# A change to a kernel

A Trainium2 kernel in Tile. Each change is traced through the code before it is run; then its result is given, and at the end why.

## The inputs

From the reference program:

~~~python
D_MODEL = 1024
BATCH = 1
SEQ = 1024
DEPTH = 1
N_META = 16
BLOCK = 128
PAD = BLOCK - N_META
WINDOW = 128
A_HEADS = 8
A_KV_HEADS = 2
A_HEAD_DIM = 64
B_HEADS = 8
B_HEAD_DIM = 64
B_Q_RANK = 256
B_KV_RANK = 128
IDX_HEADS = 4
IDX_DIM = 64
TOPK_MAX = 256
N_BUCKETS = 32
MAX_DISTANCE = 128
TOTAL_HEADS = A_HEADS + B_HEADS
D_FF = -(-8 * D_MODEL // (3 * 256)) * 256
EPS = 1e-6
NEG = -1e30
IN_WIDTHS = (A_HEADS * A_HEAD_DIM, A_KV_HEADS * A_HEAD_DIM, A_KV_HEADS * A_HEAD_DIM,
             B_Q_RANK, B_KV_RANK, IDX_HEADS * IDX_DIM, IDX_DIM, IDX_HEADS, 2 * D_MODEL)
IN_SPLITS = tuple(sum(IN_WIDTHS[:i + 1]) for i in range(len(IN_WIDTHS) - 1))
D_IN = sum(IN_WIDTHS)
kernel_name = "hybrid_gated_swa_sink_dsa_mla_block"
_drawn_inputs = setup_inputs
def setup_inputs(seed: int = 0) -> dict:
    key = jax.random.key(seed)
    ks = jax.random.split(key, 24)
    f32 = jnp.float32
    def dense(k, shape, fan_in):
        return jax.random.normal(k, shape, f32) * (fan_in ** -0.5)
    def gain(k, shape):
        return 1.0 + 0.05 * jax.random.normal(k, shape, f32)
    return {
        "x": jax.random.normal(ks[0], (BATCH, SEQ, D_MODEL), f32),
        "meta_tokens": jax.random.normal(ks[1], (N_META, D_MODEL), f32),
        "attn_norm_g": gain(ks[2], (DEPTH, D_MODEL)),
        "w_in": dense(ks[3], (DEPTH, D_MODEL, D_IN), D_MODEL),
        "b_gates": 0.02 * jax.random.normal(ks[4], (DEPTH, 2 * D_MODEL), f32),
        "q_norm_g": gain(ks[5], (DEPTH, B_Q_RANK)),
        "kv_norm_g": gain(ks[6], (DEPTH, B_KV_RANK)),
        "w_uq": dense(ks[7], (DEPTH, B_Q_RANK, B_HEADS * B_HEAD_DIM), B_Q_RANK),
        "w_uk": dense(ks[8], (DEPTH, B_KV_RANK, B_HEADS, B_HEAD_DIM), B_KV_RANK),
        "w_uv": dense(ks[9], (DEPTH, B_KV_RANK, B_HEADS, B_HEAD_DIM), B_KV_RANK),
        "idx_k_ln_g": gain(ks[10], (DEPTH, IDX_DIM)),
        "idx_k_ln_b": 0.02 * jax.random.normal(ks[11], (DEPTH, IDX_DIM), f32),
        "sinks": 0.5 * jax.random.normal(ks[12], (DEPTH, A_HEADS), f32),
        "rel_bias": 0.2 * jax.random.normal(ks[13], (N_BUCKETS, TOTAL_HEADS), f32),
        "w_branch_a": dense(ks[14], (DEPTH, A_HEADS * A_HEAD_DIM, D_MODEL), A_HEADS * A_HEAD_DIM),
        "w_branch_b": dense(ks[15], (DEPTH, B_HEADS * B_HEAD_DIM, D_MODEL), B_HEADS * B_HEAD_DIM),
        "w_out": dense(ks[16], (DEPTH, D_MODEL, D_MODEL), D_MODEL),
        "ffn_norm_g": gain(ks[17], (DEPTH, D_MODEL)),
        "w_ffn_gate": dense(ks[18], (DEPTH, D_MODEL, D_FF), D_MODEL),
        "w_ffn_up": dense(ks[19], (DEPTH, D_MODEL, D_FF), D_MODEL),
        "w_ffn_down": dense(ks[20], (DEPTH, D_FF, D_MODEL), D_FF),
        "final_norm_g": gain(ks[21], (D_MODEL,)),
    }
def setup_inputs(seed=0):
    import zlib
    import numpy as np
    out = dict(_drawn_inputs(seed))
    spreads = {}
    factors = {'attn_norm_g': 3.31,
     'b_gates': 8.0,
     'q_norm_g': 8.0,
     'kv_norm_g': 7.14,
     'idx_k_ln_g': 5.895,
     'idx_k_ln_b': 8.0,
     'sinks': 64.0,
     'rel_bias': 2.898,
     'ffn_norm_g': 6.502}
    for name, (base, spread) in spreads.items():
        noise = np.random.default_rng([zlib.crc32(name.encode()), seed]).standard_normal(out[name].shape)
        drawn = base * np.exp(spread * noise) if base else spread * noise
        out[name] = jnp.asarray(drawn.astype(out[name].dtype))
    for name, factor in factors.items():
        out[name] = (out[name] * factor).astype(out[name].dtype)
    return out
~~~

## The kernel

This version passes the check below. Parts that the changes do not touch are left out, as marked.

~~~python
from contextlib import ExitStack
import numpy as np
import concourse.bass as bass
from concourse import mybir
from concourse.masks import make_identity
F32 = mybir.dt.float32
F32R = mybir.dt.float32r
BF = mybir.dt.bfloat16
I32 = mybir.dt.int32
AF = mybir.ActivationFunctionType
ALU = mybir.AluOpType
AX = mybir.AxisListType
PSUM = bass.MemoryType.PSUM
DRAM = bass.MemoryType.DRAM
P = 128
D = 1024
KC = D // P
T = 1024
NB = T // P
NM = 16
C = NM + T
# ... lines 22 to 26 left out
EPS = 1e-6
NBUCK = 32
NT = 383
UNIT = 1024
# ... lines 31 to 33 left out
def width(j):
    return NM + P * (j + 1)
def pieces(n):
# ... lines 37 to 39 left out
        out.append(step)
        n -= step
    out.append(n)
    out = out[::-1]
    res, at = [], 0
    for s in out:
# ... lines 46 to 66 stand in the diff
        nc = self.nc
        if scale is None:
            nc.scalar.copy(hi, ps)
        else:
            nc.scalar.activation(hi, ps, AF.Copy, scale=scale)
        if lo_pool:
            nc.gpsimd.tensor_sub(lo, ps, hi.bitcast(F32))
        elif scale is None:
            nc.vector.tensor_sub(lo, ps, hi.bitcast(F32))
        else:
            nc.vector.scalar_tensor_tensor(lo, ps, scale, hi.bitcast(F32), op0=ALU.mult, op1=ALU.subtract)
    def spread(self, ps, hi, lo, scale):
        nc = self.nc
        hv = hi.rearrange("p (m e) q -> p m e q", e=2)
        lv = lo.rearrange("p (m e) q -> p m e q", e=2)
# ... lines 82 to 117 stand in the diff
        return out
    def mm3(self, ps, terms, start=True, stop=True):
        nc = self.nc
        n = len(terms)
        for i, (lh, ll, rh, rl) in enumerate(terms):
            nc.tensor.matmul(ps, lh, rh, start=start and i == 0, stop=False)
            nc.tensor.matmul(ps, lh, rl, start=False, stop=False)
            nc.tensor.matmul(ps, ll, rh, start=False, stop=stop and i == n - 1)
    def rsqrt(self, pool, v, n, tag):
        nc = self.nc
        y = pool.tile([P, n], F32, name=f"{tag}_y", tag=f"{tag}_y", bufs=1)
        a = pool.tile([P, n], F32, name=f"{tag}_a", tag=f"{tag}_a", bufs=1)
        yi = y.bitcast(I32)
        nc.vector.tensor_scalar(yi, v.bitcast(I32), 1, None, op0=ALU.logical_shift_right)
        nc.vector.tensor_scalar(yi, yi, -1.0, float(0x5F3759DF), op0=ALU.mult, op1=ALU.add)
        for _ in range(3):
            nc.vector.tensor_mul(a, y, y)
            nc.vector.scalar_tensor_tensor(a, a, -0.5, v, op0=ALU.mult, op1=ALU.mult)
            nc.vector.scalar_tensor_tensor(y, a, 1.5, y, op0=ALU.add, op1=ALU.mult)
        return y
    def run(self):
        self.phase1()
        self.phase_b()
        self.phase_mix()
        self.phase_ffn()
    def setup(self, tmp):
        nc, I, const = self.nc, self.I, self.const
# ... lines 145 to 151 left out
        self.zero = const.tile([P, 1], F32, name="zero")
        nc.vector.memset(self.zero, 0.0)
        raw = tmp.tile([rows, P], F32, name="vraw")
        at = 0
# ... lines 156 to 160 left out
        for k, name in enumerate(("idx_k_ln_g", "idx_k_ln_b")):
            for o in range(2):
                nc.scalar.dma_start(ln[k:k + 1, 64 * o:64 * o + 64], I[name])
        nc.scalar.dma_start(self.sink, I["sinks"].to_broadcast([P, 8]))
        pt = self.tp.tile([P, 512], F32, name="tp", tag="tp")
        nc.tensor.transpose(pt[:, :rows], raw, self.ident[:rows, :rows])
        nc.vector.tensor_copy(self.vec, pt[:, :rows])
        pt = self.tp.tile([P, 512], F32, name="tp", tag="tp")
# ... lines 169 to 171 left out
        nc.vector.tensor_scalar(self.vec[:, g:g + 16], self.vec[:, g:g + 16], 0.5, None, op0=ALU.mult)
        g = self.col["q_norm_g"]
        nc.vector.tensor_scalar(self.vec[:, g:g + 2], self.vec[:, g:g + 2], 0.125, None, op0=ALU.mult)
    def bias_tables(self, tmp):
        nc, I = self.nc, self.I
        self.bias_dram = [self.dr.tile([P, 8, NT], F32, name=f"bias_dram{k}") for k in range(2)]
        hot = tmp.tile([NBUCK, 2, NT], F32, name="hot")
# ... lines 179 to 196 stand in the diff
        self.nc.sync.dma_start(dst, skew)
    def phase1(self):
        nc, I = self.nc, self.I
        self.bqkv_dram = self.dr.tile([P, NB + 1, 384], F32, name="bqkv_dram")
        self.gate_dram = self.dr.tile([16, P, T], F32, name="gate_dram")
        self.oa_dram = self.dr.tile([P, 4, T], F32, name="oa_dram")
# ... lines 203 to 212 stand in the diff
            self.scores = [None] + [scp.tile([P, width(j)], F32, name=f"score{j}") for j in range(1, NB)]
# ... lines 214 to 232 stand in the diff
        self.xtiles = {}
        for b in (0, 1, 2, 3, NB, 4, 5, 6, 7):
            n = NM if b == NB else P
            t = self.xtiles[b] = xp.tile([n, D], F32, name=f"x{b}")
            nc.sync.dma_start(t, I["meta_tokens"] if b == NB else I["x"][0][P * b:P * b + P, :])
    def norm_x(self, xp):
        nc, I = self.nc, self.I
        gcol = self.col["attn_norm_g"]
        tiles = self.xtiles
        st = [xp.tile([P, 5], F32, name=f"ss{h}") for h in range(2)]
# ... lines 243 to 245 left out
        for half in range(2):
            blocks = list(range(4 * half, 4 * half + 4)) + ([NB] if half == 0 else [])
            ss = st[half]
# ... lines 249 to 256 left out
            for k in range(KC):
                pt = self.tp.tile([P, 512], F32, name="tp", tag="tp")
                for i in range(4):
                    nc.tensor.transpose(pt[:, P * i:P * i + P], tiles[4 * half + i][:, P * k:P * k + P], self.ident)
                cols = slice(NM + 512 * half, NM + 512 * half + 512)
                self.split(pt, self.xt_hi[:, k, cols], self.xt_lo[:, k, cols], scale=self.vec[:, gcol + k:gcol + k + 1])
            if half == 0:
                pt = self.tp.tile([P, 512], F32, name="tp", tag="tp")
                for k in range(KC):
                    nc.tensor.transpose(pt[:, NM * k:NM * k + NM], tiles[NB][:, P * k:P * k + P], self.ident[:NM, :NM])
                mv = xp.tile([P, KC, NM], F32, name="mv")
                nc.vector.tensor_mul(mv, pt[:, :P].rearrange("p (k t) -> p k t", k=KC),
                                     self.vec[:, gcol:gcol + KC].unsqueeze(2).to_broadcast([P, KC, NM]))
                self.split(mv, self.xt_hi[:, :, :NM], self.xt_lo[:, :, :NM])
    def tok(self, b):
        return slice(0, NM) if b == NB else slice(NM + P * b, NM + P * b + P)
    def x_terms(self, b, w, wcols):
        c = self.tok(b)
        return [(self.xt_hi[:, k, c], self.xt_lo[:, k, c], w[k][0][:, wcols], w[k][1][:, wcols]) for k in range(KC)]
    def win(self, lo, n):
# ... lines 277 to 283 stand in the diff
        iq = ip.tile([P, NB, 256], F32, name="iq")
        for b in [NB] + list(range(NB)):
            n = NM if b == NB else P
            ps = self.mm.tile([P, 512], F32, name="ps", tag="ps")
            lo = 68 if b == NB else 0
            self.mm3(ps[:n, lo:324], self.x_terms(b, w, slice(lo, 324)))
# ... lines 290 to 292 left out
            nc.vector.tensor_scalar(iw[:, b, :], ps[:, 320:324], 1.0 / 16, None, op0=ALU.mult)
            if b == 0:
                continue
            nc.scalar.copy(iq[:, b, :], ps[:, :256])
        NBP = NB + 1
        mu = ip.tile([P, NBP], F32, name="mu")
# ... lines 299 to 305 stand in the diff
        nc.vector.tensor_scalar(var, var, 1.0 / 64, EPS, op0=ALU.mult, op1=ALU.add)
        r = self.rsqrt(ip, var, NBP, "rk")
        ikd = ip.tile([P, NBP, 2, 64], F32, name="ikd")
# ... lines 309 to 315 stand in the diff
            for i, b in enumerate(bs):
                nc.tensor.transpose(pt[:, n * i:n * i + n], ikd[:n, b].rearrange("p o d -> p (o d)"), self.ident[:n, :n])
            c = slice(self.tok(bs[0]).start, self.tok(bs[-1]).stop)
            nc.vector.tensor_scalar(val[:, c], pt[:, :n * len(bs)], self.lnT[:, 0:1], self.lnT[:, 1:2], op0=ALU.mult, op1=ALU.add)
            nc.scalar.copy(ikT[:, c], val[:, c])
# ... lines 321 to 327 stand in the diff
                nc.tensor.transpose(pt[:, P * h:P * h + P], dup[:, h].rearrange("p o d -> p (o d)"), self.ident)
            iqt = [ip.tile([P, 4, P], F32R, name=nm, tag=nm, bufs=2) for nm in ("iqh", "iql")]
            self.split(pt.rearrange("p (h q) -> p h q", h=4), *iqt)
            for h in range(4):
                r = ip.tile([P, C], F32, name="relu", tag="relu", bufs=2)
                for at, n in pieces(W):
                    ps = self.sp.tile([P, 512], F32, name="s", tag="s")
                    nc.tensor.matmul(ps[:, :n], iqt[0][:, h, :], ikT[:, at:at + n], start=True, stop=False)
                    nc.tensor.matmul(ps[:, :n], iqt[1][:, h, :], ikT[:, at:at + n], start=False, stop=True)
                    nc.scalar.activation(r[:, at:at + n], ps[:, :n], AF.Relu)
                wcol = iw[:, j, h:h + 1]
                s = self.scores[j]
                if h == 0:
                    nc.vector.tensor_scalar(s, r[:, :W], wcol, None, op0=ALU.mult)
                else:
                    nc.vector.scalar_tensor_tensor(s, r[:, :W], wcol, s, op0=ALU.mult, op1=ALU.add)
            self.causal(self.scores[j][:, W - P:], P, 0, LOW)
    def causal(self, ap, n, off, fill):
        self.nc.gpsimd.affine_select(out=ap, in_=ap, pattern=[[-1, n]], compare_op=ALU.is_ge, fill=fill, base=off, channel_multiplier=1)
    def window_masks(self):
        b = self.bt_a
        g = self.nc.gpsimd
        g.affine_select(out=b, in_=b, pattern=[[0, 8], [-1, 256]], compare_op=ALU.is_ge, fill=NEG, base=P, channel_multiplier=1)
        g.affine_select(out=b, in_=b, pattern=[[0, 8], [1, 256]], compare_op=ALU.is_gt, fill=NEG, base=0, channel_multiplier=-1)
# ... lines 352 to 400 stand in the diff
                for m in range(2):
                    self.feature_cols(ps[:, m, :], wq, slice(P * m, P * m + P), NM + 256 * u, 256)
                self.spread(ps, qhi, qlo[0], 0.125)
                for b in range(2 * u, 2 * u + 2):
                    self.window_block(ap, g, b, (qhi, qlo[0]), ka[g])
    def window_block(self, ap, g, b, q, ka):
        nc = self.nc
        qc = slice(P * (b % 2), P * (b % 2) + P)
        W = 144 if b == 0 else 256
        k0 = NM + P * (b - 1) if b else 0
        pr = ap.tile([P, 4, 256], F32, name="pa", tag="pa", bufs=2)
        mx = ap.tile([P, 4], F32, name="mxa", tag="mxa", bufs=2)
        for hp in range(2):
            ps = self.sp.tile([P, 512], F32, name="s", tag="s")
# ... lines 415 to 422 stand in the diff
        es = ap.tile([P, 4], F32, name="esa", tag="esa", bufs=2)
        nm = ap.tile([P, 4], F32, name="nma", tag="nma", bufs=2)
        su = ap.tile([P, 4], F32, name="sua", tag="sua", bufs=2)
        nc.vector.tensor_scalar(nm, mx, -1.0, None, op0=ALU.mult)
        nc.vector.tensor_add(es, self.sink[:, 4 * g:4 * g + 4], nm)
        nc.scalar.activation(es, es, AF.Exp)
        for h in range(4):
            nc.scalar.activation(pr[:, h, :W], pr[:, h, :W], AF.Exp, bias=nm[:, h:h + 1], accum_out=su[:, h:h + 1])
        nc.vector.tensor_add(su, su, es)
        nc.vector.reciprocal(su, su)
        for h in range(4):
            nc.gpsimd.tensor_scalar(pr[:, h, :W], pr[:, h, :W], su[:, h:h + 1], 1.0, op0=ALU.mult, op1=ALU.mult)
        acc = self.pv.tile([P, 512], F32, name="pv", tag="pv")
        tiles = [(NB, 0, NM), (0, NM, P)] if b == 0 else [(b - 1, 0, P), (b, P, P)]
        for i, (blk, at, n) in enumerate(tiles):
            pt = self.tp.tile([P, 512], F32, name="tp", tag="tp")
# ... lines 439 to 451 left out
    def merge_heads(self, pool, acc, o):
        nc = self.nc
        _, nh, nq = acc.shape
# ... lines 455 to 460 left out
    def select_topk(self, ap):
# ... lines 462 to 476 left out
        def count(js, op, at=None):
            for j in js:
                junk = ap.tile([P, C], BF, name="cj", tag="cj", bufs=1)
                nc.vector.tensor_scalar(junk[:, :width(j)], self.scores[j], (thr if at is None else at)[:, j - 1:j], None,
                                        op0=op, op1=ALU.add, accum_out=cnt[:, j - 1:j])
        def signs(js):
            for j in js:
                junk = ap.tile([P, C], BF, name="sj", tag="sj", bufs=1)
                nc.scalar.activation(junk[:, :width(j)], self.scores[j], AF.Sign, bias=thr[:, j - 1:j], scale=-1.0,
                                     accum_out=cnt[:, j - 1:j])
# ... lines 487 to 500 left out
        def flush(ap_):
            a_ = aux[:, :ap_.shape[1]]
            nc.vector.scalar_tensor_tensor(a_, ap_, -1.0, ap_, op0=ALU.mult, op1=ALU.max)
            nc.vector.scalar_tensor_tensor(ap_, a_, 1.1754944e-38, ap_, op0=ALU.is_ge, op1=ALU.mult)
        flush(thr)
        up = ap.tile([P, n], F32, name="up")
        nc.vector.scalar_tensor_tensor(up, thr, -1.0, thr, op0=ALU.mult, op1=ALU.max)
        nc.vector.scalar_tensor_tensor(up, up, 1.2 * 2.0 ** -24, thr, op0=ALU.mult, op1=ALU.add)
# ... lines 509 to 513 left out
        nc.vector.scalar_tensor_tensor(ua, ca, float(TOPK), ua, op0=ALU.is_ge, op1=ALU.mult)
        nc.vector.tensor_add(ta, ta, ua)
        count(range(1, NB), ALU.is_gt)
        nc.vector.tensor_scalar(cnt, cnt, -1.0, float(TOPK), op0=ALU.mult, op1=ALU.add)
        for j in range(1, NB):
# ... lines 519 to 526 stand in the diff
            nc.vector.scalar_tensor_tensor(eq[:, :W], s, t, eq[:, :W], op0=ALU.is_gt, op1=ALU.add)
            nc.vector.tensor_scalar(self.mask[j], eq[:, :W], -1.0, -NEG, op0=ALU.add, op1=ALU.mult)
            self.causal(self.mask[j][:, W - P:], P, 0, NEG)
    def gates(self):
# ... lines 531 to 555 stand in the diff
        self.clear(self.vm.rearrange("p h d -> p (h d)"))
        self.kvp = self.b_es.enter_context(self.pool("kv"))
        self.kv0 = self.keys_values(self.kvp, 0)
# ... lines 559 to 568 stand in the diff
            qlo = [wp.tile([P, 4, 256], F32R, name=f"qlo{k}") for k in range(2)]
            for t in qlo:
                self.clear_lo(t)
            self.unit = 0
            for g in range(2):
                kb, vb = self.keys_values(self.kvp, 1) if g else self.kv0
                for sb in range(4):
                    self.sparse_block(wp, g, sb, kb, vb, pm, qlo[sb % 2])
        self.b_es.close()
        self.mask_es.close()
    def latents(self, bp, lp):
        nc = self.nc
        qn = [bp.tile([P, 2, T], F32R, name=f"qn{k}") for k in range(2)]
        ck = [bp.tile([P, C], F32R, name=f"ck{k}") for k in range(2)]
        gq, gk = self.col["q_norm_g"], self.col["kv_norm_g"]
# ... lines 584 to 590 stand in the diff
                pt = self.tp.tile([P, 512], F32, name="tp", tag="tp")
                for i, b in enumerate(bs):
                    nc.tensor.transpose(pt[:, n * i:n * i + n], raw[:n, i, P * c:P * c + P], self.ident[:n, :n])
                if c < 2:
                    cols = slice(P * bs[0], P * bs[-1] + P)
                    self.split(pt, qn[0][:, c, cols], qn[1][:, c, cols], scale=self.vec[:, gq + c:gq + c + 1])
                else:
                    cols = slice(self.tok(bs[0]).start, self.tok(bs[-1]).stop)
                    self.split(pt[:, :n * len(bs)], ck[0][:, cols], ck[1][:, cols], scale=self.vec[:, gk:gk + 1])
        return qn, ck
    def keys_values(self, bp, g):
        nc = self.nc
        ck, wuk, wuv = self.lat[1], self.wuk, self.wuv
        kb = bp.tile([P, 4, C], F32R, name="kb", tag="kb")
        vb = bp.tile([P, NB, 4, 2, 64], F32R, name="vb", tag="vb")
        for m in range(2):
            wc = slice(256 * g + P * m, 256 * g + P * m + P)
            at = 0
            for n in SPL:
# ... lines 610 to 616 stand in the diff
            ps = self.mm.tile([P, 2, 256], F32, name="ps", tag="ps")
            n = NM if b == NB else P
            for i in range(1 if b == NB else 2):
                c = self.tok(b + i)
                self.mm3(ps[:n, i, :], [(ck[0][:, c], ck[1][:, c], wuv[0][0][:, wc], wuv[0][1][:, wc])])
            if b == NB:
                vm = self.vm.rearrange("p (m e) (o d) -> p m e o d", e=2, o=2)
                src = ps[:NM, 0, :].rearrange("p (m e d) -> p m e d", e=2, d=64)
                for e in range(2):
                    t = bp.tile([NM, 2, 2, 64], F32R, name=f"vt{e}", tag=f"vt{e}", bufs=1)
                    self.split(src[:, :, e, :], t[:, :, 0, :], t[:, :, 1, :])
                    nc.scalar.copy(vm[32 * e:32 * e + NM, :, e], t.bitcast(F32))
            else:
                src = ps.rearrange("p b (h d) -> p b h d", h=4)
                self.split(src, vb[:, b:b + 2, :, 0, :], vb[:, b:b + 2, :, 1, :])
        return kb, vb
    def sparse_block(self, wp, g, sb, kb, vb, pm, qlo):
        nc = self.nc
        qn, wuq = self.lat[0], self.wuq
        col = 256 * sb
        qhi = wp.tile([P, 4, 256], F32R, name="qhi", tag="qhi", bufs=2)
        ps = self.mm.tile([P, 2, 256], F32, name="ps", tag="ps")
        for m in range(2):
            wc = slice(256 * g + P * m, 256 * g + P * m + P)
            self.mm3(ps[:, m, :], [(wuq[k][0][:, wc], wuq[k][1][:, wc], qn[0][:, k, col:col + 256], qn[1][:, k, col:col + 256])
# ... lines 642 to 644 left out
        for par in range(2):
            j = 2 * sb + par
            nw = min(256, width(j))
            t = wp.tile([P, 4, 256], F32, name=f"near{par}", tag=f"near{par}", bufs=1)
            nc.gpsimd.tensor_add(t[:, :, :nw], self.bt_b[:, 4 * g:4 * g + 4, 256 - nw:],
                                 self.mask[j][:, width(j) - nw:].unsqueeze(1).to_broadcast([P, 4, nw]))
            near.append(t)
        for pair in range(2):
            pmq = wp.tile([P, 2, 64], F32, name="pmq", tag="pmq", bufs=2)
            nc.gpsimd.memset(pmq, 0.0)
# ... lines 655 to 661 stand in the diff
    def softmax_row(self, wp, j, q, h, qc, kb, near, p, pmq):
        nc = self.nc
        W = width(j)
        nw = min(256, W)
        st = wp.tile([P, 4], F32, name="st", tag="st", bufs=6)
        init = LOW
        for at, n in pieces(W):
            ps = self.sp.tile([P, 512], F32, name="s", tag="s")
            for k in range(2):
                nc.tensor.matmul(ps[:, :n], q[k][:, h, qc:qc + P], kb[:, h, at:at + n], start=k == 0, stop=k == 1)
            cut = max(at, min(at + n, W - nw))
            for lo, hi in ((at, cut), (cut, at + n)):
                if lo == hi:
                    continue
                in1 = near[:, h, lo - (W - nw):hi - (W - nw)] if lo >= W - nw else self.mask[j][:, lo:hi]
                nc.vector.tensor_tensor_reduce(out=p[:, lo:hi], in0=ps[:, lo - at:hi - at], in1=in1, scale=1.0, scalar=init,
# ... lines 678 to 682 left out
        for dst, src in ((pmq, p[:, :NM]), (p[:, NM:W], p[:, NM:W])):
            nc.gpsimd.tensor_scalar(dst, src, st[:, 3:4], 1.0, op0=ALU.mult, op1=ALU.mult)
    def weighted_values(self, bp2, g, sb, pair, prs, pmq, vb, pm):
# ... lines 686 to 688 left out
        acc = self.pv.tile([P, 2, 256], F32, name="pv", tag="pv")
        pt = self.tp.tile([P, 512], F32, name="tp", tag="tp")
        for par in range(2):
            nc.tensor.transpose(pt[:64, P * par:P * par + P], pmq[:, par, :], self.ident)
        self.split(pt[:64, :256], pmt[0][:64], pmt[1][:64])
        for e in range(2):
            h = 2 * pair + e
            for r in range(0, 2 * sb + 2, 2):
                last = r == 2 * sb
                pt = self.tp.tile([P, 512], F32, name="tp", tag="tp")
                slots = [(r, 0), (r, 1), (r + 1, 1)] if last else [(r, 0), (r, 1), (r + 1, 0), (r + 1, 1)]
                for i, (rr, par) in enumerate(slots):
                    nc.tensor.transpose(pt[:, P * i:P * i + P], prs[par, e][:, NM + P * rr:NM + P * rr + P], self.ident)
                n = P * len(slots)
                t = [bp2.tile([P, 512], F32R, name=nm, tag=nm, bufs=3) for nm in ("pth", "ptl")]
                self.split(pt[:, :n], t[0][:, :n], t[1][:, :n])
# ... lines 705 to 711 left out
            for k in range(2):
                nc.tensor.matmul(acc[:, e, :], self.vm[:, h, :], pmt[k], start=False, stop=k == 1)
        o = bp2.tile([P, 1, 256], F32, name="o", tag="o", bufs=2)
        self.merge_heads(bp2, acc, o)
        self.split(o[:, 0, :], *[t[:, 2 * g + pair, 256 * sb:256 * sb + 256] for t in self.ob], lo_pool=True)
# ... lines 717 to 722 stand in the diff
            with self.pool("mixw", side="right") as op:
                oa = [op.tile([P, 4, T], F32R, name=f"oa{k}") for k in range(2)]
                for c in range(4):
                    raw = op.tile([P, T], F32, name="oraw", tag="oraw", bufs=1)
                    nc.sync.dma_start(raw, self.oa_dram[:, c, :])
                    self.split(raw, oa[0][:, c, :], oa[1][:, c, :], lo_pool=True)
                o = [oa, self.ob]
                for m in range(KC):
                    if m % 2 == 0:
                        w = [self.weights(wp, I[nm][0][:, P * m:P * m + 256].rearrange("(k p) n -> p k n", p=P))
                             for nm in ("w_branch_a", "w_branch_b")]
                    mc = slice(P * (m % 2), P * (m % 2) + P)
                    for half in range(2):
                        hc = slice(512 * half, 512 * half + 512)
                        s = []
                        for br in range(2):
                            gt = op.tile([P, 512], F32, name=f"g{br}", tag=f"g{br}", bufs=2)
                            nc.sync.dma_start(gt, self.gate_dram[8 * br + m, :, hc])
                            ps = self.mm.tile([P, 512], F32, name="ps", tag="ps")
# ... lines 742 to 757 left out
                        ps = self.mm.tile([P, 512], F32, name="ps", tag="ps")
# ... lines 759 to 761 left out
    def row_scale(self, pool, blocks, tag):
        nc = self.nc
        n = len(blocks)
        ss = pool.tile([P, n], F32, name=f"{tag}_ss", tag=f"{tag}_ss")
# ... lines 766 to 770 left out
    def phase_ffn(self):
        nc, I = self.nc, self.I
# ... lines 773 to 775 left out
        with self.pool("fw") as wp:
            for half in range(2):
# ... lines 778 to 783 left out
                for k in range(KC):
                    pt = self.tp.tile([P, 512], F32, name="tp", tag="tp")
                    for i in range(4):
                        nc.tensor.transpose(pt[:, P * i:P * i + P], xs[i][:, P * k:P * k + P], self.ident)
                    cols = slice(512 * half, 512 * half + 512)
# ... lines 789 to 791 left out
            for f0 in range(0, NF, G):
# ... lines 793 to 796 left out
                for i, half in order:
                    hc = slice(512 * half, 512 * half + 512)
                    pg, pu = [self.mm.tile([P, 512], F32, name="ps", tag="ps") for _ in range(2)]
                    for ps, w in zip((pg, pu), ws[i]):
                        self.mm3(ps, [(w[k][0], w[k][1], hn[0][:, k, hc], hn[1][:, k, hc]) for k in range(KC)])
                    sg = wp.tile([P, 512], F32, name="sg", tag="sg", bufs=2)
                    nc.scalar.activation(sg, pg, AF.Silu)
                    nc.vector.tensor_mul(sg, sg, pu)
                    self.split(sg, act[0][:, i, hc], act[1][:, i, hc])
                wd = self.weights(w2, I["w_ffn_down"][0][P * f0:P * (f0 + G), :].rearrange("(k p) n -> p k n", p=P))
                for b in range(NB):
                    bc = slice(P * b, P * b + P)
                    for nh in range(2):
                        nc_ = slice(512 * nh, 512 * nh + 512)
                        ps = self.sp.tile([P, 512], F32, name="s", tag="s")
                        self.mm3(ps, [(act[0][:, i, bc], act[1][:, i, bc], wd[i][0][:, nc_], wd[i][1][:, nc_]) for i in range(G)])
                        h = self.h1[:, b, nc_]
                        nc.vector.tensor_add(h, ps, h)
                    if f0 + G == NF:
                        r = self.row_scale(wp, [b], f"rf{b % 2}")
                        y = wp.tile([P, D], F32, name="y", tag=f"xs{b % 2}", bufs=1)
# ... lines 818 to 823 stand in the diff
def bucket_onehot():
    d = np.maximum(255 - np.arange(NT), 0)
    half = NBUCK // 2
    large = half + (np.log(np.maximum(d, 1).astype(np.float32) / half) / np.float32(np.log(128 / half)) * (NBUCK - half)).astype(np.int32)
    b = np.where(d < half, d, np.minimum(large, NBUCK - 1))
    hot = np.zeros((NBUCK, 2, NT), np.float32)
    hot[b, :, np.arange(NT)] = 1.0
    hot[NBUCK - 1, 1, :] -= 1.0
    return hot
def kernel(**inputs):
# ... lines 834 to 839 left out
    I = {k: nc.dram_tensor(f"in_{k}", a.shape, mybir.dt.from_np(a.dtype), kind="ExternalInput").ap() for k, a in arrays.items()}
# ... lines 841 to 845 left out
~~~

## The check

Each version is built for the chip and then run in the instruction-level simulator with its race detector on. The run must end, and the outputs must be finite and agree with the reference within bounds. A version can fail by a data race, a semaphore race, a deadlock, NaN or inf, wrong values, a read of memory that it has not written, or a refusal by the build. The simulator fills memory that was never written with NaN and refuses most reads of bytes that still belong to an earlier tile. Tile gives a tile its slot at its first write; tiles of one tag take their slots in the order in which the code first writes them, while other ready work may be reordered; a deadlock over slots is found when the kernel is built.

## Change 1, to the kernel above

~~~diff
--- before.py
+++ after.py
@@ -46,21 +46,22 @@
         res.append((at, s))
         at += s
     return res
-def block_kernel(tc, nc, I, out, dbg=None):
-    dbg = dbg or {}
+def block_kernel(tc, nc, I, out):
     es = ExitStack()
     with es:
-        mm = es.enter_context(tc.tile_pool(name="mm", bufs=3, space=PSUM))
-        sp = es.enter_context(tc.tile_pool(name="sp", bufs=2, space=PSUM))
-        tp = es.enter_context(tc.tile_pool(name="tp", bufs=2, space=PSUM))
-        pv = es.enter_context(tc.tile_pool(name="pv", bufs=1, space=PSUM))
         dr = es.enter_context(tc.tile_pool(name="dr", bufs=1, space=DRAM))
         const = es.enter_context(tc.tile_pool(name="const", bufs=1))
-        Program(tc, nc, I, out, dbg, mm, sp, tp, pv, dr, const).run()
+        Program(tc, nc, I, out, dr, const).run()
 class Program:
-    def __init__(self, tc, nc, I, out, dbg, mm, sp, tp, pv, dr, const):
-        self.tc, self.nc, self.I, self.out, self.dbg = tc, nc, I, out, dbg
-        self.mm, self.sp, self.tp, self.pv, self.dr, self.const = mm, sp, tp, pv, dr, const
+    def __init__(self, tc, nc, I, out, dr, const):
+        self.tc, self.nc, self.I, self.out, self.dr, self.const = tc, nc, I, out, dr, const
+        self.ps_es = ExitStack()
+    def psum(self, mm, sp, tp, pv):
+        self.ps_es.close()
+        for name, n in (("mm", mm), ("sp", sp), ("tp", tp), ("pv", pv)):
+            if n:
+                pool = self.ps_es.enter_context(self.tc.tile_pool(name=name, bufs=n, space=PSUM, reuse_waits="tile"))
+                setattr(self, name, pool)
     def pool(self, name, bufs=1, side=None):
         return self.tc.tile_pool(name=name, bufs=bufs, side=side, reuse_waits="tile")
     def split(self, ps, hi, lo, scale=None, lo_pool=False):
@@ -82,36 +83,40 @@
         for e in range(2):
             own, other = slice(64 * e, 64 * e + 64), slice(64 - 64 * e, 128 - 64 * e)
             nc.scalar.activation(hv[own, :, e, :], ps[own], AF.Copy, scale=scale)
-            nc.vector.scalar_tensor_tensor(lv[own, :, e, :], ps[own], scale, hv[own, :, e, :].bitcast(F32),
+            nc.vector.scalar_tensor_tensor(lv[:64, :, e, :], ps[own], scale, hv[own, :, e, :].bitcast(F32),
                                            op0=ALU.mult, op1=ALU.subtract)
             nc.gpsimd.tensor_scalar(hv[other, :, e, :], hv[own, :, e, :].bitcast(F32), 1.0, 1.0, op0=ALU.mult, op1=ALU.mult)
     def clear(self, ap):
         self.nc.gpsimd.tensor_copy(ap, self.zero.to_broadcast([P, ap.shape[1]]))
     def clear_lo(self, lo):
-        lv = lo.rearrange("p (m e) q -> p m e q", e=2)
-        for e in range(2):
-            other = slice(64 - 64 * e, 128 - 64 * e)
-            for m in range(lv.shape[1]):
-                self.nc.gpsimd.tensor_copy(lv[other, m, e, :], self.zero[other].to_broadcast([64, lv.shape[3]]))
-    def stack(self, ps, own, hi_at, dst):
-        nc = self.nc
-        h, l = slice(64 * hi_at, 64 * hi_at + 64), slice(64 - 64 * hi_at, 128 - 64 * hi_at)
-        nc.scalar.copy(dst[h], ps[own])
-        nc.vector.tensor_sub(dst[l], ps[own], dst[h].bitcast(F32))
-    def weights(self, pool, src, tag="w", bufs=None, raw_pool=None):
-        nc = self.nc
-        p, kc, n = src.shape
-        per = min(kc, max(1, UNIT // n))
+        v = lo.rearrange("p h q -> p (h q)")[64:]
+        self.nc.gpsimd.tensor_copy(v, self.zero[64:].to_broadcast([64, v.shape[1]]))
+    def stack(self, ps, own, dst):
+        nc = self.nc
+        if own.start == 0:
+            nc.scalar.copy(dst[:64], ps[own])
+            nc.vector.tensor_sub(dst[64:], ps[own], dst[:64].bitcast(F32))
+        else:
+            nc.scalar.copy(dst[64:], ps[own])
+            nc.gpsimd.tensor_scalar(dst[:64], dst[64:].bitcast(F32), 1.0, 1.0, op0=ALU.mult, op1=ALU.mult)
+            nc.vector.tensor_sub(dst[64:], ps[own], dst[64:].bitcast(F32))
+    def weights(self, pool, src, tag="w", unit=UNIT, raw_bufs=2, bufs=None):
+        nc = self.nc
+        srcs = src if isinstance(src, list) else [src]
+        p, kc = srcs[0].shape[:2]
+        n = sum(a.shape[2] for a in srcs)
+        per = min(kc, max(1, unit // n))
         out = []
         for k0 in range(0, kc, per):
             kn = min(per, kc - k0)
             t = []
-            for nm, dt in (("raw", F32), ("hi", F32R), ("lo", F32R)):
-                pl, tg, bf = (raw_pool or pool, "w", 2) if nm == "raw" else (pool, tag, bufs)
-                size = UNIT if tg == "w" else per * n
-                tl = pl.tile([p, size], dt, name=f"{tg}_{nm}", tag=f"{tg}_{nm}", bufs=bf)
+            for nm, dt, bf in (("raw", F32, raw_bufs), ("hi", F32R, bufs), ("lo", F32R, bufs)):
+                tl = pool.tile([p, unit], dt, name=f"{tag}_{nm}", tag=f"{tag}_{nm}", bufs=bf)
                 t.append(tl[:, :kn * n].rearrange("p (k n) -> p k n", k=kn))
-            nc.sync.dma_start(t[0], src[:, k0:k0 + kn, :])
+            at = 0
+            for a in srcs:
+                nc.sync.dma_start(t[0][:, :, at:at + a.shape[2]], a[:, k0:k0 + kn, :])
+                at += a.shape[2]
             nc.scalar.copy(t[1], t[0])
             nc.gpsimd.tensor_sub(t[2], t[0], t[1].bitcast(F32))
             out += [(t[1][:, k, :], t[2][:, k, :]) for k in range(kn)]
@@ -179,18 +184,12 @@
         nc.scalar.dma_start(hot, I["c_hot"])
         rb = tmp.tile([NBUCK, 16], F32, name="rb")
         nc.scalar.dma_start(rb, I["rel_bias"])
-        rbb = tmp.tile([NBUCK, 16, P], F32, name="rbb")
-        nc.vector.tensor_copy(rbb, rb.unsqueeze(2).to_broadcast([NBUCK, 16, P]))
         for k in range(2):
-            tv = tmp.tile([P, 8, NT], F32, name="tv", tag="tv")
-            for h in range(8):
-                ps = self.mm.tile([P, 512], F32, name="ps", tag="ps")
-                nc.tensor.matmul(ps[:, :NT], rbb[:, 8 * k + h, :], hot[:, k, :], start=True, stop=True)
-                if h % 2:
-                    nc.scalar.copy(tv[:, h, :], ps[:, :NT])
-                else:
-                    nc.vector.tensor_copy(tv[:, h, :], ps[:, :NT])
-            nc.sync.dma_start(self.bias_dram[k], tv)
+            ps = self.sp.tile([P, 512], F32, name="s", tag="s")
+            nc.tensor.matmul(ps[:8, :NT], rb[:, 8 * k:8 * k + 8], hot[:, k, :], start=True, stop=True)
+            tv = tmp.tile([8, NT], F32, name="tv", tag="tv", bufs=2)
+            nc.vector.tensor_copy(tv, ps[:8, :NT])
+            nc.scalar.dma_start(self.bias_dram[k].rearrange("p h n -> h p n"), tv.unsqueeze(1).to_broadcast([8, P, NT]))
     def load_bias(self, dst, k):
         src = self.bias_dram[k][:, :, :]
         skew = bass.AP(tensor=src.tensor, offset=src.offset + 127, ap=[[8 * NT - 1, P], [NT, 8], [1, 256]])
@@ -203,10 +202,10 @@
         self.mask_es = ExitStack()
         maskp = self.mask_es.enter_context(self.pool("mask"))
         self.mask = [maskp.tile([P, width(j)], BF, name=f"mask{j}") for j in range(NB)]
+        self.psum(3, 2, 2, 1)
         self.xt_es = ExitStack()
         xtp = self.xt_es.enter_context(self.pool("xt", side="right"))
-        self.wp = self.xt_es.enter_context(self.pool("w1", bufs=4, side="right"))
-        self.gp = self.xt_es.enter_context(self.pool("gt", bufs=2, side="right"))
+        self.wp = self.xt_es.enter_context(self.pool("w1", side="right"))
         self.xt_hi = xtp.tile([P, KC, C], F32R, name="xt_hi")
         self.xt_lo = xtp.tile([P, KC, C], F32R, name="xt_lo")
         with self.pool("scores") as scp:
@@ -214,19 +213,19 @@
             with self.pool("x") as xp, self.pool("setup") as tmp:
                 self.load_x(xp)
                 self.setup(tmp)
+                self.bias_tables(tmp)
                 self.norm_x(xp)
-                self.bias_tables(tmp)
-            with self.pool("bta") as bta:
-                with self.pool("idx") as ip:
-                    self.indexer(ip)
+            with self.pool("idx") as ip:
+                self.indexer(ip)
+            with self.pool("topk") as tk:
                 with self.pool("swa") as ap:
-                    self.bt_a = bta.tile([P, 8, 256], F32, name="bt_a")
+                    self.bt_a = ap.tile([P, 8, 256], F32, name="bt_a")
                     self.load_bias(self.bt_a, 0)
                     self.window_masks()
                     self.proj_tokens(ap)
                     self.window_attention(ap)
-                    self.select_topk(ap)
                     self.gates()
+                self.select_topk(tk)
         self.after_gates()
     def load_x(self, xp):
         nc, I = self.nc, self.I
@@ -277,7 +276,7 @@
         return self.I["w_in"][0][:, lo:lo + n].rearrange("(k p) n -> p k n", p=P)
     def indexer(self, ip):
         nc, I = self.nc, self.I
-        w = self.weights(self.wp, self.win(1152, 324))
+        w = self.weights(ip, self.win(1152, 324), unit=648, bufs=4)
         ik = ip.tile([P, NB + 1, 64], F32, name="ik")
         nc.gpsimd.memset(ik[:, NB, :], 0.0)
         iw = ip.tile([P, NB, 4], F32, name="iw")
@@ -299,7 +298,7 @@
         nc.vector.tensor_reduce(mu, ik, axis=AX.X, op=ALU.add)
         nc.vector.tensor_scalar(mu, mu, 1.0 / 64, None, op0=ALU.mult)
         nc.vector.tensor_sub(ik, ik, mu.unsqueeze(2).to_broadcast([P, NBP, 64]))
-        sq = ip.tile([P, NBP, 64], F32, name="sq")
+        sq = ip.tile([P, NBP, 64], F32, name="sq", tag="relu", bufs=2)
         nc.vector.tensor_mul(sq, ik, ik)
         var = ip.tile([P, NBP], F32, name="var")
         nc.vector.tensor_reduce(var, sq, axis=AX.X, op=ALU.add)
@@ -309,7 +308,7 @@
         for o in range(2):
             nc.vector.tensor_mul(ikd[:, :, o, :], ik, r.unsqueeze(2).to_broadcast([P, NBP, 64]))
         ikT = ip.tile([P, C], F32R, name="ikT")
-        val = ip.tile([P, C], F32, name="ikval")
+        val = ip.tile([P, C], F32, name="ikval", tag="relu", bufs=2)
         for bs in ([NB], [0, 1, 2, 3], [4, 5, 6, 7]):
             pt = self.tp.tile([P, 512], F32, name="tp", tag="tp")
             n = NM if bs[0] == NB else P
@@ -321,7 +320,7 @@
             nc.vector.tensor_sub(ikT[64:, c], val[64:, c], ikT[64:, c].bitcast(F32))
         for j in range(1, NB):
             W = width(j)
-            dup = ip.tile([P, 4, 2, 64], F32, name="iqd", tag="iqd", bufs=2)
+            dup = ip.tile([P, 4, 2, 64], F32, name="iqd", tag="iqd", bufs=1)
             nc.gpsimd.tensor_copy(dup, iq[:, j, :].rearrange("p (h d) -> p h d", h=4).unsqueeze(2).to_broadcast([P, 4, 2, 64]))
             pt = self.tp.tile([P, 512], F32, name="tp", tag="tp")
             for h in range(4):
@@ -352,49 +351,48 @@
     def proj_tokens(self, ap):
         nc = self.nc
         NBP = NB + 1
-        wa = self.weights(self.wp, self.win(640, 256))
-        wb = self.weights(self.wp, self.win(896, 256))
         va = self.va = ap.tile([P, NBP, 2, 2, 64], F32R, name="va")
         self.clear(va[:, NB].rearrange("p g o d -> p (g o d)"))
         ss = ap.tile([P, NBP, 2], F32, name="ssq")
         nc.vector.memset(ss, 1.0)
-        for b in [NB] + list(range(NB)):
-            n = NM if b == NB else P
-            ps = self.mm.tile([P, 512], F32, name="ps", tag="ps")
-            self.mm3(ps[:n, :256], self.x_terms(b, wa, slice(0, 256)))
-            self.mm3(ps[:n, 256:], self.x_terms(b, wb, slice(0, 256)))
-            src = ps[:n, :P].rearrange("p (h d) -> p h d", h=2)
-            self.split(src, va[:n, b, :, 0, :], va[:n, b, :, 1, :])
-            raw = ap.tile([P, 384], F32, name="bqkv", tag="pa", bufs=2)
-            nc.scalar.activation(raw[:n, :256], ps[:n, P:384], AF.Square, accum_out=ss[:n, b, 0:1])
-            nc.scalar.activation(raw[:n, 256:], ps[:n, 384:], AF.Square, accum_out=ss[:n, b, 1:2])
-            sb = ss[:, b, :]
-            nc.vector.tensor_scalar(sb[:, 0:1], sb[:, 0:1], 1.0 / 256, EPS, op0=ALU.mult, op1=ALU.add)
-            nc.vector.tensor_scalar(sb[:, 1:2], sb[:, 1:2], 1.0 / 128, EPS, op0=ALU.mult, op1=ALU.add)
-            r = self.rsqrt(ap, sb, 2, "rb")
-            nc.vector.tensor_scalar(raw[:n, :256], ps[:n, P:384], r[:n, 0:1], None, op0=ALU.mult)
-            nc.vector.tensor_scalar(raw[:n, 256:], ps[:n, 384:], r[:n, 1:2], None, op0=ALU.mult)
-            nc.sync.dma_start(self.bqkv_dram[:n, b, :], raw[:n, :])
+        for part in range(2):
+            n0 = 256 if part == 0 else 128
+            cols = [self.win(768, 256)] if part == 0 else [self.win(640, 128), self.win(1024, 128)]
+            w = self.weights(self.wp, cols, tag="wa", unit=512, bufs=4)
+            for b in list(range(NB)) + ([NB] if part else []):
+                n = NM if b == NB else P
+                ps = self.mm.tile([P, 512], F32, name="ps", tag="ps")
+                self.mm3(ps[:n, :256], self.x_terms(b, w, slice(0, 256)))
+                if part:
+                    src = ps[:n, :P].rearrange("p (h d) -> p h d", h=2)
+                    self.split(src, va[:n, b, :, 0, :], va[:n, b, :, 1, :])
+                raw = ap.tile([P, 256], F32, name="bqkv", tag="bqkv", bufs=2)[:n, :n0]
+                s1 = ss[:, b, part:part + 1]
+                src = ps[:n, 256 - n0:256]
+                nc.scalar.activation(raw, src, AF.Square, accum_out=s1[:n])
+                nc.vector.tensor_scalar(s1, s1, 1.0 / n0, EPS, op0=ALU.mult, op1=ALU.add)
+                r = self.rsqrt(ap, s1, 1, "rb")
+                nc.vector.tensor_scalar(raw, src, r[:n], None, op0=ALU.mult)
+                nc.sync.dma_start(self.bqkv_dram[:n, b, 256 * part:256 * part + n0], raw)
     def feature_cols(self, ps, w, wcols, lo, n):
         self.mm3(ps, [(w[k][0][:, wcols], w[k][1][:, wcols], self.xt_hi[:, k, lo:lo + n], self.xt_lo[:, k, lo:lo + n])
                       for k in range(KC)])
     def window_attention(self, ap):
         nc = self.nc
-        wk = self.weights(self.wp, self.win(512, 128))
-        ka = [[ap.tile([P, C], F32R, name=f"ka{g}{o}") for o in range(2)] for g in range(2)]
+        wk = self.weights(self.wp, self.win(512, 128), tag="wa", unit=512, bufs=4)
+        ka = [ap.tile([P, C], F32R, name=f"ka{g}") for g in range(2)]
         at = 0
         for n in SPL:
             ps = self.mm.tile([P, 512], F32, name="ps", tag="ps")
             self.feature_cols(ps[:, :n], wk, slice(0, P), at, n)
             for g in range(2):
-                for o in range(2):
-                    self.stack(ps[:, :n], slice(64 * g, 64 * g + 64), o, ka[g][o][:, at:at + n])
+                self.stack(ps[:, :n], slice(64 * g, 64 * g + 64), ka[g][:, at:at + n])
             at += n
         qlo = [ap.tile([P, 4, 256], F32R, name=f"qlo{k}") for k in range(1)]
         for t in qlo:
             self.clear_lo(t)
         for g in range(2):
-            wq = self.weights(self.wp, self.win(256 * g, 256))
+            wq = self.weights(self.wp, self.win(256 * g, 256), tag="wa", unit=512, bufs=4)
             for u in range(4):
                 qhi = ap.tile([P, 4, 256], F32R, name="qhi", tag="qhi", bufs=1)
                 ps = self.mm.tile([P, 2, 256], F32, name="ps", tag="ps")
@@ -415,8 +413,8 @@
             for e in range(2):
                 h = 2 * hp + e
                 s = ps[:, 256 * e:256 * e + W]
-                nc.tensor.matmul(s, q[0][:, h, qc], ka[e][:, k0:k0 + W], start=True, stop=False)
-                nc.tensor.matmul(s, q[1][:, h, qc], ka[e][:, k0:k0 + W], start=False, stop=True)
+                nc.tensor.matmul(s, q[0][:, h, qc], ka[:, k0:k0 + W], start=True, stop=False)
+                nc.tensor.matmul(s, q[1][:, h, qc], ka[:, k0:k0 + W], start=False, stop=True)
                 nc.vector.tensor_tensor_reduce(out=pr[:, h, :W], in0=s, in1=self.bt_a[:, 4 * g + h, 256 - W:], scale=1.0,
                                                scalar=self.sink[:, 4 * g + h:4 * g + h + 1], op0=ALU.add, op1=ALU.max,
                                                accum_out=mx[:, h:h + 1])
@@ -519,8 +517,8 @@
             W = width(j)
             s = self.scores[j]
             t = thr[:, j - 1:j]
-            eq = ap.tile([P, C], BF, name="cj", tag="cj", bufs=1)
-            rank = ap.tile([P, C], mybir.dt.int16, name="rank", tag="pa", bufs=2)
+            eq = ap.tile([P, C], BF, name="sj", tag="sj", bufs=1)
+            rank = ap.tile([P, C], mybir.dt.int16, name="rank", tag="rank", bufs=1)
             nc.vector.tensor_scalar(eq[:, :W], s, t, None, op0=ALU.is_equal)
             nc.vector.tensor_tensor_scan(rank[:, :W], eq[:, :W], eq[:, :W], 0.0, op0=ALU.add, op1=ALU.max)
             nc.vector.scalar_tensor_tensor(eq[:, :W], rank[:, :W], cnt[:, j - 1:j], eq[:, :W], op0=ALU.is_le, op1=ALU.mult)
@@ -531,25 +529,22 @@
         nc = self.nc
         b0 = self.col["b_gates"]
         for u in range(8):
-            w = self.weights(self.wp, self.win(1476 + 256 * u, 256))
+            w = self.weights(self.wp, self.win(1476 + 256 * u, 256), unit=512, bufs=6)
             for m in range(2):
                 c = 2 * u + m
                 for half in range(2):
                     ps = self.mm.tile([P, 512], F32, name="ps", tag="ps")
                     self.feature_cols(ps, w, slice(P * m, P * m + P), NM + 512 * half, 512)
-                    t = self.gp.tile([P, 512], F32, name="gt", tag="gt")
+                    t = self.wp.tile([P, 512], F32, name="gt", tag="gt", bufs=2)
                     nc.scalar.activation(t, ps, AF.Tanh, scale=0.5, bias=self.vec[:, b0 + c:b0 + c + 1])
                     nc.sync.dma_start(self.gate_dram[c, :, 512 * half:512 * half + 512], t)
     def after_gates(self):
         nc, I = self.nc, self.I
         self.b_es = ExitStack()
         bp = self.bp = self.b_es.enter_context(self.pool("sla"))
-        self.bt_b = bp.tile([P, 8, 256], F32, name="bt_b")
-        self.load_bias(self.bt_b, 1)
-        wr = lambda a, tag: self.weights(bp, a, tag, raw_pool=self.wp)
-        self.wuq = wr(I["w_uq"][0].rearrange("(k p) n -> p k n", p=P), "wuq")
-        self.wuk = wr(I["w_uk"].rearrange("o c h d -> c o (h d)"), "wuk")
-        self.wuv = wr(I["w_uv"].rearrange("o c h d -> c o (h d)"), "wuv")
+        self.wuq = self.weights(bp, I["w_uq"][0].rearrange("(k p) n -> p k n", p=P), unit=512, bufs=4, raw_bufs=1)
+        self.wuk = self.weights(bp, I["w_uk"].rearrange("o c h d -> c o (h d)"), unit=512, bufs=4, raw_bufs=1)
+        self.wuv = self.weights(bp, I["w_uv"].rearrange("o c h d -> c o (h d)"), unit=512, bufs=4, raw_bufs=1)
         with self.pool("slr") as lp:
             self.lat = self.latents(bp, lp)
         self.vm = bp.tile([P, 4, P], F32R, name="vm")
@@ -559,10 +554,13 @@
         self.xt_es.close()
     def phase_b(self):
         nc, I = self.nc, self.I
+        self.psum(1, 3, 2, 2)
         self.ob_es = ExitStack()
         obp = self.ob_es.enter_context(self.pool("ob", side="right"))
         self.ob = [obp.tile([P, 4, T], F32R, name=f"ob{k}") for k in range(2)]
         with self.pool("slb", side="right") as wp:
+            self.bt_b = wp.tile([P, 8, 256], F32, name="bt_b")
+            self.load_bias(self.bt_b, 1)
             pm = [wp.tile([P, 256], F32R, name=f"pm{k}") for k in range(4)]
             for t in pm:
                 self.clear(t)
@@ -584,7 +582,8 @@
         for bs in ([NB], [0, 1, 2, 3], [4, 5, 6, 7]):
             n = NM if bs[0] == NB else P
             raw = lp.tile([P, 4, 384], F32, name="braw", tag="braw", bufs=2)
-            nc.sync.dma_start(raw[:n, :len(bs), :], self.bqkv_dram[:n, bs[0]:bs[-1] + 1, :])
+            c0 = 256 if n == NM else 0
+            nc.sync.dma_start(raw[:n, :len(bs), c0:], self.bqkv_dram[:n, bs[0]:bs[-1] + 1, c0:])
             for c in range(3):
                 if n == NM and c < 2:
                     continue
@@ -610,7 +609,7 @@
                 ps = self.mm.tile([P, 512], F32, name="ps", tag="ps")
                 self.mm3(ps[:, :n], [(wuk[0][0][:, wc], wuk[0][1][:, wc], ck[0][:, at:at + n], ck[1][:, at:at + n])])
                 for e in range(2):
-                    self.stack(ps[:, :n], slice(64 * e, 64 * e + 64), e, kb[:, 2 * m + e, at:at + n])
+                    self.stack(ps[:, :n], slice(64 * e, 64 * e + 64), kb[:, 2 * m + e, at:at + n])
                 at += n
         wc = slice(256 * g, 256 * g + 256)
         for b in [NB] + list(range(0, NB, 2)):
@@ -655,7 +654,7 @@
             prs = {}
             for e in range(2):
                 for par in range(2):
-                    p = prs[par, e] = wp.tile([P, C], F32, name="pb", tag="pb", bufs=6)
+                    p = prs[par, e] = wp.tile([P, C], F32, name="pb", tag="pb", bufs=8)
                     self.softmax_row(wp, 2 * sb + par, (qhi, qlo), 2 * pair + e, P * par, kb, near[par], p,
                                      pmq[:, par, 32 * e:32 * e + NM])
             self.weighted_values(wp, g, sb, pair, prs, pmq, vb, pm)
@@ -717,6 +716,7 @@
     def phase_mix(self):
         nc, I = self.nc, self.I
         self.h_es = ExitStack()
+        self.psum(4, 3, 1, 0)
         wp = self.wp = self.h_es.enter_context(self.pool("w2", bufs=4))
         with self.pool("mixed") as mp:
             mx = [mp.tile([P, KC, T], F32R, name=f"mx{k}") for k in range(2)]
@@ -818,6 +818,7 @@
                         nc.vector.scalar_tensor_tensor(y, self.h1[:, b, :], r[:, 0:1], gb, op0=ALU.mult, op1=ALU.mult)
                         nc.sync.dma_start(self.out[0, P * b:P * b + P, :], y)
         self.h_es.close()
+        self.ps_es.close()
 _INS = ["x", "meta_tokens", "attn_norm_g", "w_in", "b_gates", "q_norm_g", "kv_norm_g", "w_uq", "w_uk", "w_uv",
         "idx_k_ln_g", "idx_k_ln_b", "sinks", "rel_bias", "w_branch_a", "w_branch_b", "w_out", "ffn_norm_g",
         "w_ffn_gate", "w_ffn_up", "w_ffn_down", "final_norm_g"]
~~~

### Trace

**Step 1. The hunks, in order.**
- `block_kernel`, `psum`: PSUM pools are reopened per phase with counts (mm, sp, tp, pv).
- `spread`: the lo half always goes to `lv[:64]`; `clear_lo` zeroes partitions 64 to 127.
- `stack`: hi on 0 to 63, lo on 64 to 127, with a new in-place branch.
- `weights`: list sources, `unit`, `raw_bufs`, `bufs`; tags `{tag}_raw/hi/lo`.
- `bias_tables`: one 8-row matmul on tag `s`, broadcast DMA to `bias_dram`.
- `phase1`: `psum(3, 2, 2, 1)`, `w1` at default bufs, `gt` pool gone, pool `topk`, `bias_tables` before `norm_x`.
- `indexer`: weights in `ip` with `unit=648, bufs=4`; `sq` and `val` join tag `relu`; `iqd` bufs 1.
- `proj_tokens`: two parts, tag `wa`, tag `bqkv`.
- `window_attention`, `window_block`: one `ka` per group, tag `wa`.
- `select_topk`: `eq` on `sj`, `rank` on its own tag.
- `gates`: `unit=512, bufs=6`; `gt` in `self.wp`.
- `after_gates`: three weight sets on tag `w` in `bp`, `bufs=4`.
- `phase_b`: `psum(1, 3, 2, 2)`; `bt_b` moved here.
- `latents`: offset `c0`; `keys_values`: new `stack`; `pb` bufs 8.
- `phase_mix`: `psum(4, 3, 1, 0)`; `ps_es.close()` at the end.

**Step 2. PSUM banks.** Every printed PSUM tile is 512 fp32 per partition, one bank. The sums are 3+2+2+1, 1+3+2+2 and 4+3+1+0, each 8. In `phase_b`, `mm` has one slot: each printed `ps` is read by `stack`, `split` or `spread` before the next is written. The FFN holds `pg, pu` together, 2 of 4 slots. No printed line uses `pv` after `psum(4, 3, 1, 0)`.

**Step 3. Do the weight slots cover what is live at once?**
- Indexer: per = 648 // 324 = 2, kc = 8, so 4 hi and 4 lo tiles, `bufs=4`. Exactly enough.
- `wa` in `proj_tokens`: n = 256, per = 2, 4 tiles, 4 slots. Part 1 waits for part 0's last matmul, which does not depend on part 1.
- `wk`: n = 128, per = 4, 2 tiles. `wq`: 4 tiles, after `wk`'s readers finish.
- Gates: 4 live out of 6.
- `after_gates`: `w_uq` has kc = 2, n = 512, per = 1, 2 tiles; `w_uk` and `w_uv` have kc = 1, n = 512, one tile each. Total 4, all live into `phase_b`, `bufs=4`.
- `phase_mix`: two sources, kc = 4, n = 256, per = 4, one tile each, pool bufs 4.

No set asks for more slots than its tag owns.

**Step 4. Tag `relu`, two slots.** `sq` (9×64×4 = 2304 bytes) is last read by the `var` reduce. `val` (4160 bytes) takes the other slot and is last read by `tensor_sub(ikT[64:, c], val[64:, c], ...)`. The first `relu` tile reuses `sq`'s slot, the second `val`'s; both are written after matmuls that read `ikT`. No cycle forms.

**Step 5. Is the split product still right?** For e = 0, `hv` holds q-hi on 0 to 63 and its copy on 64 to 127; for e = 1 the reverse, the same values. `lv` holds q-lo on 0 to 63 and zero above, from `clear_lo`. `ka` holds k-hi below and k-lo above. The two matmuls give qh·kh + qh·kl, then ql·kh + 0. In the `else` branch of `stack`, the scalar copy writes hi to `dst[64:]`, GpSimd copies it to `dst[:64]`, and the subtract overwrites `dst[64:]` element for element; Tile orders that write after the GpSimd read. In both functions the PSUM input and the SBUF input start on the same partition, and each instruction has one SBUF tensor input, so the two-quadrant hang condition is not met. GpSimd touches only SBUF.

**Step 6. `proj_tokens` columns.** From `IN_WIDTHS`: v is 640 to 768, the q latent 768 to 1024, the kv latent 1024 to 1152. Part 0 loads 768 to 1024, n0 = 256, `src = ps[:n, 0:256]`, stored to columns 0 to 256 for b = 0 to 7. Part 1 loads v then kv, n0 = 128, `src = ps[:n, 128:256]`, stored to columns 256 to 384 for b = 0 to 8. Block NB never gets columns 0 to 256; `c0 = 256 if n == NM else 0` skips them in the load and `if n == NM and c < 2: continue` skips them in `raw`. Rows 16 to 127 of `s1` at NB come from `memset(ss, 1.0)`.

**Step 7. Is the bias matmul a legal operand shape?** `NT = 383`. The new line is `nc.tensor.matmul(ps[:8, :NT], rb[:, 8 * k:8 * k + 8], hot[:, k, :], ...)`, all F32: K = 32, M = 8, N = 383, 1532 bytes, inside one bank. Rows 0 to 7 of `ps` are written and only those are copied into `tv`. The values are Σ over buckets of `rb[b, 8k+h]·hot[b, k, n]`, as before, without the partition broadcast.

**Step 8. Is the broadcast store legal?** The destination `rearrange("p h n -> h p n")` has shape [8, 128, 383] and names every element of `bias_dram[k]` once. The source is `tv` as [8, 128, 383] with step 0 in the middle dim, partitions from dim 0. The Trainium skill, "DMA: Bandwidth & Descriptors", allows a repeating source, and picks the engine count as the largest k up to 16 dividing the slowest dims: 8 here. That gives 128 runs of 1532 bytes per engine, far below 65,535 descriptors. It is a plain F32 copy, legal from the scalar queue. `load_bias` reads through `src.tensor` of the same tile; the largest offset is 127 + 127×3063 + 7×383 + 255 = 392,064, below 128×3064 = 392,192.

**Step 9. `select_topk`.** `eq` takes the one `sj` slot after the last `signs` junk write, and each trip j releases `eq` and `rank` before j+1 writes them. Pool `topk` is open around `swa` and closes inside `scores`, so the scores are live. The tiles in lines 462 to 476 are left out.

**Step 10. SBUF space.** In the indexer phase: `xt` 66,560; masks 9,472; scores 18,368; `w1` with `wa` 20,480, `w` 28,672, `gt` 4,096; `ip` weights 25,920, `iq` 8,192, `relu` 8,320, `iqh/iql` 8,192, `ikd` 4,608, `ikT` 4,160, `ik` 2,304, `iqd` 2,048. The sum is 211,392 bytes plus small tiles and `const`, against about 212,992 usable by the Trainium skill, "SBUF — State Buffer". That leaves 1,600 bytes if all of `w1` counts at once; `iw`, `mu`, `var` and the rsqrt tiles take some 300 before padding. The `const` tiles are left out, so the total cannot be closed. In the `swa` phase: 147,648 common, plus `bt_a` 8,192, `va` 9,216, `ka` 8,320, `qlo` and `qhi` 8,192, `pa` 8,192, `bqkv` 2,048, and `topk` 6,240, about 198,000 before unseen tiles. `phase_b` gains two `pb` slots, 8,320 bytes, while `bt_b` only moves; that total cannot be formed.

**Step 11. Weighing.** No step reaches a certain fault. Slots match live counts, the split algebra holds, and every moved read has its writer. The open risk is a refusal for space in the indexer phase, which depends on unprinted tiles. The riskiest new access is the load of `bqkv_dram` for block NB, whose first 256 columns are no longer written; `c0 = 256 if n == NM else 0` closes it. The version is forecast to pass, with a build refusal as the next most likely result.

Verdict before the run: it passes the check (chance of passing: 57 in 100).

### Result

The version passed the check.

## Why change 1 passed

A near version produced NaN or inf:

~~~text
NonfiniteError: bqkv_dram_60 has 4096 nan elements, 66.66666666666666%
~~~

From that version to this one:

~~~diff
--- before.py
+++ after.py
@@ -583,5 +583,6 @@
             n = NM if bs[0] == NB else P
             raw = lp.tile([P, 4, 384], F32, name="braw", tag="braw", bufs=2)
-            nc.sync.dma_start(raw[:n, :len(bs), :], self.bqkv_dram[:n, bs[0]:bs[-1] + 1, :])
+            c0 = 256 if n == NM else 0
+            nc.sync.dma_start(raw[:n, :len(bs), c0:], self.bqkv_dram[:n, bs[0]:bs[-1] + 1, c0:])
             for c in range(3):
                 if n == NM and c < 2:
~~~

The easiest place to break is the reload of `bqkv_dram` in `latents`. The new `proj_tokens` loops `for b in list(range(NB)) + ([NB] if part else [])`, so part 0, which stores columns 0 to 256, never runs for block NB. Part 1 stores only columns 256 to 384, with n = 16 rows. In the kernel before the change, `dma_start(self.bqkv_dram[:n, b, :], raw[:n, :])` wrote all 384 columns for NB, which protected the full-width load.

The near version kept `self.bqkv_dram[:n, bs[0]:bs[-1] + 1, :]`. For `bs = [NB]` it reads 16 × 384 = 6144 elements, of which 16 × 256 = 4096 were never written: two thirds, the count and percentage in the message for `bqkv_dram_60`.

The deciding rule comes from the check: unwritten memory is filled with NaN. The message shows that the load alone is reported, although `if n == NM and c < 2: continue` keeps those columns out of every transpose. `c0 = 256 if n == NM else 0` narrows both sides of the DMA to the 128 written columns. On a chip the wider load would likely move stale bytes that no printed line uses (not run); the pass shows nothing about the chip.

The trace in hindsight. The forecast was right. Step 6 decided it: block NB lacks columns 0 to 256 and `c0` skips them; step 11 named that load as the riskiest, which the near version's message confirms. The result shows no step's claim false. Step 10's sums recount to 211,392 and 147,648, and the swa total to 198,048; step 8's 392,064 also holds. The result settles the open doubt on SBUF space in steps 10 and 11: the build accepted it. Steps 2, 9 and 10 rested partly on left-out lines. Step 8 assumed, without a printed rule, that the hand-built `skew` load is ordered after the new store; the race detector raised nothing.

To carry over. When a change drops a block or a column range from the stores into a DRAM scratch tile, list the written region per block and compare it with every DMA that reloads the tile, even where later code skips the loaded columns.
